# A change to a kernel

A Trainium2 kernel in Tile for eight cores. Each change is traced through the code before it is run; then its result is given, and at the end why.

## The inputs

From the reference program:

~~~python
D_MODEL = 1024
BATCH = 1
SEQ = 1024
DEPTH = 1
CHUNK = 64
HEAD_DIM = 64
A_HEADS = 4
A_LEFT_CHUNKS = 8
A_MAX_REL = 128
B_HEADS = 4
C_HEADS = 4
IDX_HEADS = 4
IDX_DIM = 64
TOPK_MAX = 256
N_BRANCH = 3
MIX_W = 256
D_FF = 2816
CONV_W = 3
Q_BLOCK = 128
ROPE_THETA = 10000.0
EPS = 1e-6
NEG = -1e30
COL_SIZES = (MIX_W, MIX_W, MIX_W,
             MIX_W, MIX_W, MIX_W, B_HEADS,
             MIX_W, HEAD_DIM, HEAD_DIM,
             IDX_HEADS * IDX_DIM, IDX_DIM, IDX_HEADS,
             N_BRANCH * D_MODEL)
N_IN = sum(COL_SIZES)
kernel_name = "hybrid_streaming_encoder"
_drawn_inputs = setup_float32
def setup_float32(seed: int = 0) -> dict:
    key = jax.random.key(0)
    ks = jax.random.split(key, 16)
    f32 = jnp.float32
    nrm = lambda k, shape, s: jax.random.normal(k, shape, f32) * s
    return {
        'x': nrm(ks[0], (BATCH, SEQ, D_MODEL), 1.0),
        'c': nrm(ks[1], (BATCH, D_MODEL), 1.0),
        'w_ada': nrm(ks[2], (DEPTH, D_MODEL, 6 * D_MODEL), D_MODEL ** -0.5),
        'b_ada': nrm(ks[3], (DEPTH, 6 * D_MODEL), 0.01),
        'norm_g': 1.0 + nrm(ks[4], (DEPTH, 4, D_MODEL), 0.05),
        'w_in': nrm(ks[5], (DEPTH, D_MODEL, N_IN), D_MODEL ** -0.5),
        'b_gate': nrm(ks[6], (DEPTH, N_BRANCH, D_MODEL), 0.01),
        'rel_table': nrm(ks[7], (DEPTH, A_HEADS, 2 * A_MAX_REL + 1), 0.2),
        'b_forget': jax.random.uniform(ks[8], (DEPTH, B_HEADS), f32, 1.0, 4.0),
        'w_branch': nrm(ks[9], (DEPTH, N_BRANCH, MIX_W, D_MODEL), MIX_W ** -0.5),
        'w_out': nrm(ks[10], (DEPTH, D_MODEL, D_MODEL), D_MODEL ** -0.5),
        'w_up': nrm(ks[11], (DEPTH, D_MODEL, 2 * D_FF), D_MODEL ** -0.5),
        'conv_w': nrm(ks[12], (DEPTH, CONV_W, D_FF), CONV_W ** -0.5),
        'conv_b': nrm(ks[13], (DEPTH, D_FF), 0.01),
        'w_down': nrm(ks[14], (DEPTH, D_FF, D_MODEL), D_FF ** -0.5),
    }
def setup_float32(seed=0):
    import zlib
    import numpy as np
    out = dict(_drawn_inputs(seed))
    spreads = {}
    factors = {'b_ada': 2.851, 'b_gate': 28.165, 'rel_table': 4.098, 'conv_b': 8.0}
    for name, (base, spread) in spreads.items():
        noise = np.random.default_rng([zlib.crc32(name.encode()), seed]).standard_normal(out[name].shape)
        drawn = base * np.exp(spread * noise) if base else spread * noise
        out[name] = __import__('jax').numpy.asarray(drawn.astype(out[name].dtype))
    for name, factor in factors.items():
        out[name] = (out[name] * factor).astype(out[name].dtype)
    return out
def setup_inputs():
    return {k: jnp.asarray(v).astype(jnp.bfloat16) for k, v in setup_float32(0).items()}
~~~

## The kernel

This version passes the check below. Parts that the changes do not touch are left out, as marked.

~~~python
import numpy as np
import ml_dtypes
from concourse import mybir
import concourse.bass as bass
BF = mybir.dt.bfloat16
F16 = mybir.dt.float16
F32 = mybir.dt.float32
AL = mybir.AluOpType
AF = mybir.ActivationFunctionType
AX = mybir.AxisListType
G8 = [list(range(8))]
NEG = -1e30
NIT = 13
def input_shard_spec():
    return {}
def _consts():
    bf = ml_dtypes.bfloat16
    ident = np.eye(128, dtype=np.float32)
    anti = ident[::-1].copy()
    cb = np.concatenate([ident, anti, np.ones((128, 128), np.float32)], 1).astype(bf)
    tri = np.triu(np.ones((128, 128), np.float32))
    pw = np.tile((2.0 ** -np.arange(0, 32)).astype(np.float32)[None], (128, 1))
# ... lines 23 to 42 left out
    ang = np.tile((pos[:, None] * inv[None]).T, (4, 1))
# ... lines 44 to 60 left out
def kernel(tc, ins, outs):
# ... lines 62 to 69 left out
    dscr = nc.dram_tensor("d_scr", [512], BF)
    pid = nc.sync.partition_id()
    isb = pid // 4
    colh = pid * 64 + isb * 512
    x_d = ins["x"][0]
    win = ins["w_in"][0].rearrange("(k p) n -> p k n", p=128)
    wad = ins["w_ada"][0].rearrange("(k p) n -> p k n", p=128)
    wup = ins["w_up"][0].rearrange("(k p) n -> p k n", p=128)
    wdn = ins["w_down"][0].rearrange("(k p) n -> p k n", p=128)
    wbr = ins["w_branch"][0].rearrange("b (k p) n -> p (b k) n", p=128)
    wou = ins["w_out"][0].rearrange("(k p) n -> p k n", p=128)
    def pool(fn, **kw):
        cm = fn(**kw)
        return cm, cm.__enter__()
    cP, P = pool(tc.sbuf_pool, name="per", bufs=1)
    cZ, ZP = pool(tc.sbuf_pool, name="zone", bufs=1)
    TAGS = {"mT": "a2k", "x1b": "a2k", "yo0": "ysb0", "yo1": "ysb1", "gT": "tg", "hm": "tz", "F": "tz2", "yc": "tz2"}
    def T(shape, dt, name):
        return P.tile(shape, dt, name=name, tag=TAGS.get(name, name))
    def Z(kb, shape, dt, name):
        return ZP.tile(shape, dt, name=name, tag=name, offset=int(kb * 1024))
    cPS, PS = pool(tc.psum_pool, name="psb", bufs=2)
    cPB, PB = pool(tc.psum_pool, name="pss", bufs=4)
    def big(dt=F32, n=1024):
        return PS.tile([128, n], dt, name="big")
    def sml(dt=F32, n=512):
        return PB.tile([128, n], dt, name="sml")
    mm = nc.tensor.matmul
    V = nc.vector
    S = nc.scalar
    g = nc.gpsimd
    SYNC = mybir.DependencyInfo(mybir.DependencyClass.Sync, mybir.DependencyReason.DATA)
    issued = []
    hold = []
    def ld(out, src, nbytes, win_=1 << 20):
        d = nc.sync.dma_start(out=out, in_=src)
        acc = 0
        for i_, b_ in reversed(issued):
            acc += b_
            if acc >= win_:
                tc.add_manual_dep(d.ins, i_.name, SYNC, reason="pace")
                break
        if hold:
            tc.add_manual_dep(d.ins, hold.pop().ins.name, SYNC, reason="pace")
        issued.append((d.ins, nbytes))
        return d
    cMS = tc.manual_schedule()
    cMS.__enter__()
    MB = 1 << 20
# ... lines 119 to 123 left out
    ld(cb[:], cb_d[:, :], 98304)
    ident = cb[:, 0:128]
    anti = cb[:, 128:256]
    onesb = cb[:, 256:384]
    wa1 = Z(32, [128, 8, 256], BF, "wa1")
    ld(wa1[:], wad[:, :, bass.ds(pid * 256, 256)], MB // 2)
    xo = T([128, 1024], BF, "xo")
    ld(xo[:], x_d[bass.ds(pid * 128, 128), :], MB // 4)
    relr = T([1, 257], BF, "relr")
    ld(relr[:], ins["rel_table"][0][bass.ds(pid % 4, 1), :], 514)
    cso = Z(141, [128, 384], F16, "cso")
    wC = Z(44, [128, 8, 712], BF, "wC")
    ld(cso[:], cso_d[bass.ds(pid, 1), :, :].rearrange("a p f -> (a p) f"), 98304, 700000)
    for k in range(0, 4, 2):
        ld(wC[:, k:k + 2, :], win[:, k:k + 2, 1536:2248], 364544, 1500000)
    qcT = T([128, 4, 128], BF, "qcT")
    qiT = T([64, 4, 128], BF, "qiT")
    kvo = T([128, 256], BF, "kvo")
    kvall = Z(88, [128, 8, 256], BF, "kvall")
    kcT = kvall[64:128, :, 0:128]
    kiT = kvall[0:64, :, 0:128]
    lfo = T([128, 8], BF, "lfo")
    lfall = T([128, 8, 8], BF, "lfall")
    lq = T([128, 8], F32, "lq")
    fb32 = T([128, 4], F32, "fb32")
    zk = Z(8, [128, 128], F16, "zk")
    tk1 = Z(9, [128, 128], F16, "tk1")
    tk2 = Z(10, [128, 128], F16, "tk2")
    wi = T([128, 4], F32, "wi")
    zq = Z(4, [128, 512], F16, "zq")
    dw = T([128, 4, 128], BF, "dw")
    tq1 = Z(5, [128, 512], F16, "tq1")
    tq2 = Z(6, [128, 512], F16, "tq2")
    qTa = Z(60, [128, 1024], BF, "qTa")
    kTa = Z(62, [128, 1024], BF, "kTa")
    vh = T([128, 8, 65], BF, "vh")
    drow = T([1, 256], BF, "drow")
    d32 = T([1, 2], F32, "d32")
    drz = T([1, 256], BF, "drz")
    F = T([128, 256], BF, "F")
    V.memset(drz[:], 0.0)
    V.memset(kvo[:, 192:256], 1.0)
    g.memset(qTa[64:96, :], 0.0)
    g.memset(qTa[96:128, :], 1.0)
    g.memset(kTa[64:128, :], 0.0)
# ... lines 169 to 173 left out
    S.activation(out=dum[:, 0:1], in_=mhalf[:, 0:1], func=AF.Tanh)
    P1T = T([128, 88], F32, "P1T")
    p = sml(BF, 1024)
    nc.tensor.transpose(p[:, 0:88], P1[:], ident[0:88, 0:88])
    V.tensor_copy(out=P1T[:], in_=p[:, 0:88])
    ngT, cT, baT = P1T[:, 0:32], P1T[:, 32:40], P1T[:, 40:88]
    cth = T([128, 8], F32, "cth")
    S.activation(out=cth[:], in_=cT, func=AF.Tanh, scale=0.5)
    cact = T([128, 8], BF, "cact")
    ch = T([128, 8], F32, "ch")
    V.tensor_scalar(out=ch[:], in0=cT, scalar1=0.5, scalar2=None, op0=AL.mult)
    V.scalar_tensor_tensor(out=cact[:], in0=cth[:], scalar=1.0, in1=ch[:], op0=AL.add, op1=AL.mult)
    m1 = T([128, 2], F32, "m1")
    p = sml()
    for i in range(7):
        mm(p[:, 0:384], lhsT=ident, rhs=cb[:], start=i == 0, stop=i == 6)
    p = sml()
    for f in range(2):
        for k in range(8):
            mm(p[:, f:f + 1], lhsT=wa1[:, k, f * 128:f * 128 + 128], rhs=cact[:, k:k + 1], start=k == 0, stop=k == 7)
    V.tensor_copy(out=m1[:], in_=p[:, 0:2])
    p = sml()
    for i in range(14):
        mm(p[:, 0:256], lhsT=wa1[:, i % 8, 0:128], rhs=wa1[:, i % 8, :], start=i == 0, stop=i == 13)
    def gather(dst, srcap, pat="R p f -> S p R f", kind="repeat"):
        with tc.collective(replica_groups=G8, shared_outs=[dst], sems=1) as cc:
            (rv,) = cc.sems
            n = cc.remote_dma_broadcast_einops(dst, srcap, remote_sem=rv, **{kind: pat})
            cc.wait_inc(rv, n, acquire=[dst])
    def rstd(out, src, n):
        V.tensor_scalar(out=out, in0=src, scalar1=1.0 / 1024, scalar2=1e-6, op0=AL.mult, op1=AL.add)
        g.tensor_tensor(out=out, in0=out, in1=mhalf[:, 0:n], op=AL.pow)
# ... lines 206 to 210 left out
    xn = Z(0, [128, 1024], BF, "xn")
    with tc.collective(replica_groups=G8, shared_outs=[M1[:]], sems=1) as cc:
        n_ = cc.remote_dma_broadcast_einops(M1[:], m1[:], remote_sem=cc.sems[0], repeat="R p f -> S p R f")
        hold.append(S.activation(out=jq[:], in_=xo[:], func=AF.Square, accum_out=s0[:, 0:1]))
        for k in range(4, 8, 2):
            ld(wC[:, k:k + 2, :], win[:, k:k + 2, 1536:2248], 364544, 1500000)
        rotm = cso[:, 256:384]
        bfo = T([128, 4], BF, "bfo")
        ld(bfo[:], ins["b_forget"][0:1, :].to_broadcast([128, 4]), 1024)
        bg3 = T([3, 128], BF, "bg3")
        ld(bg3[:], ins["b_gate"][0].flatten()[bass.ds(pid * 384, 384)].rearrange("(a f) -> a f", a=3), 768)
        P2 = T([88, 128], BF, "P2")
        fl = T([128, 16], F32, "fl")
        ld(fl[:], fl_d[bass.ds(pid, 1), :, :].rearrange("a p f -> (a p) f"), 8192)
        rstd(s0[:, 1:2], s0[:, 0:1], 1)
        V.tensor_scalar(out=xn[:], in0=xo[:], scalar1=s0[:, 1:2], scalar2=None, op0=AL.mult)
        cc.wait_inc(cc.sems[0], n_, acquire=[M1[:]])
    M1f = M1[:].rearrange("p r f -> p (r f)")
    V.tensor_tensor(out=b1[:], in0=M1f[:, 0:8], in1=baT[:, 0:8], op=AL.add)
    V.tensor_tensor(out=a1[:], in0=M1f[:, 8:16], in1=baT[:, 8:16], op=AL.add)
    V.scalar_tensor_tensor(out=a1[:], in0=a1[:], scalar=1.0, in1=ngT[:, 0:8], op0=AL.add, op1=AL.mult)
    hTo = T([128, 8, 128], BF, "hTo")
    hTh = [Z(16, [128, 8, 512], BF, "hTh0"), Z(24, [128, 8, 512], BF, "hTh1")]
    for q4 in range(4):
        p = sml(BF, 1024)
        for e in range(2):
            k = q4 * 2 + e
            nc.tensor.transpose(p[:, e * 128:e * 128 + 128], xn[:, k * 128:k * 128 + 128], ident)
        for e in range(2):
            k = q4 * 2 + e
            if q4 % 2 == 0:
                S.activation(out=hTo[:, k, :], in_=p[:, e * 128:e * 128 + 128], func=AF.Identity, scale=a1[:, k:k + 1], bias=b1[:, k:k + 1])
            else:
                V.tensor_scalar(out=hTo[:, k, :], in0=p[:, e * 128:e * 128 + 128], scalar1=a1[:, k:k + 1], scalar2=b1[:, k:k + 1], op0=AL.mult, op1=AL.add)
    def qrope(w):
        ws_ = slice(w * 256, w * 256 + 256)
        V.tensor_tensor(out=v2(tq1[:, ws_]), in0=v2(zq[:, ws_]), in1=b2_(cso[:, 0:128]), op=AL.mult)
        p = sml()
        mm(p[:, 0:256], lhsT=rotm, rhs=zq[:, ws_], start=True, stop=True)
        V.tensor_tensor(out=v2(tq2[:, ws_]), in0=v2(p[:, 0:256]), in1=b2_(cso[:, 128:256]), op=AL.mult)
        dst = (qiT, qcT)[w]
        for hf in range(2):
            dv = dst[w * 64:w * 64 + 64].rearrange("p (g e) s -> p g e s", e=2)[:, :, hf, :]
            sl = slice(hf * 64, hf * 64 + 64)
            V.tensor_tensor(out=dv, in0=v2(tq1[sl, ws_]), in1=v2(tq2[sl, ws_]), op=AL.add)
    b2_ = lambda a: a.rearrange("p (g s) -> p g s", g=1).to_broadcast([128, 2, 128])
    v2 = lambda a: a.rearrange("p (g s) -> p g s", g=2)
    with tc.collective(replica_groups=G8, shared_outs=[hTh[0][:], hTh[1][:], kvall[:], lfall[:]], sems=4) as cc:
        def hsend(hf):
            return cc.remote_dma_broadcast_einops(hTh[hf][:], hTo[:, hf * 4:hf * 4 + 4, :].rearrange("p k s -> p (k s)"), remote_sem=cc.sems[hf], repeat="R p f -> S p R f")
        ns = [hsend(0)]
        p = sml()
        pk_ = p[:, 0:128]
        p2_ = sml()
        for k in range(8):
            mm(pk_[0:64, :], lhsT=wC[:, k, 644:708], rhs=hTo[:, k, :], start=k == 0, stop=k == 7, tile_position=(0, 0))
        for k in range(8):
            mm(pk_[64:128, :], lhsT=wC[:, k, 260:324], rhs=hTo[:, k, :], start=k == 0, stop=k == 7, tile_position=(0, 64))
        for k in range(8):
            mm(p2_[:, 0:64], lhsT=hTo[:, k, :], rhs=wC[:, k, 324:388], start=k == 0, stop=k == 7)
        for c0 in (0, 708):
            o_ = 64 if c0 == 0 else 68
            for k in range(8):
                mm(p2_[:, o_:o_ + 4], lhsT=hTo[:, k, :], rhs=wC[:, k, c0:c0 + 4], start=k == 0, stop=k == 7)
        S.activation(out=zk[:], in_=pk_, func=AF.Copy)
        p = sml()
        mm(p[:, 0:128], lhsT=rotm, rhs=zk[:], start=True, stop=True)
        V.tensor_tensor(out=tk1[:], in0=zk[:], in1=cso[:, 0:128], op=AL.mult)
        S.activation(out=kvo[:, 128:192], in_=p2_[:, 0:64], func=AF.Copy)
        S.activation(out=wi[:], in_=p2_[:, 68:72], func=AF.Copy, scale=1.0 / 32)
        V.tensor_tensor(out=tk2[:], in0=p[:, 0:128], in1=cso[:, 128:256], op=AL.mult)
        kadd = V.tensor_tensor(out=kvo[:, 0:128], in0=tk1[:], in1=tk2[:], op=AL.add)
        nkv = cc.remote_dma_broadcast_einops(kvall[:], kvo[:], remote_sem=cc.sems[2], repeat="R p f -> S p R f")
        ns.append(hsend(1))
        V.tensor_copy(out=d32[:, 0:1], in_=relr[:, 256:257])
        V.tensor_scalar(out=drow[:, 0:256], in0=relr[:, 1:257], scalar1=d32[:, 0:1], scalar2=None, op0=AL.subtract)
        def qproj(w):
            p = sml()
            for gi, c0 in (((0, 388), (1, 516)) if w == 0 else ((0, 4), (1, 132))):
                for k in range(8):
                    mm(p[:, gi * 128:gi * 128 + 128], lhsT=wC[:, k, c0:c0 + 128], rhs=hTo[:, k, :], start=k == 0, stop=k == 7)
            S.activation(out=zq[:, w * 256:w * 256 + 256], in_=p[:, 0:256], func=AF.Copy, scale=1.0 if w == 0 else 0.125)
        qproj(0)
        qrope(0)
        V.tensor_tensor(out=fb32[:], in0=p2_[:, 64:68], in1=bfo[:], op=AL.add)
        S.activation(out=lq[:, 0:4], in_=fb32[:], func=AF.Abs)
        S.activation(out=lq[:, 0:4], in_=lq[:, 0:4], func=AF.Exp, scale=-1.0)
        S.activation(out=lq[:, 0:4], in_=lq[:, 0:4], func=AF.Ln, bias=1.0)
        V.scalar_tensor_tensor(out=lq[:, 4:8], in0=fb32[:], scalar=0.0, in1=lq[:, 0:4], op0=AL.min, op1=AL.subtract)
        V.tensor_copy(out=lfo[:, 0:4], in_=lq[:, 4:8])
        V.tensor_tensor(out=lfo[:, 4:8], in0=lq[:, 4:8], in1=lfo[:, 0:4], op=AL.subtract)
        for h in range(4):
            V.tensor_scalar(out=dw[:, h, :], in0=ident, scalar1=wi[:, h:h + 1], scalar2=None, op0=AL.mult)
        qproj(1)
        qrope(1)
        p = sml()
        for i in range(8):
            mm(p[:], lhsT=hTo[:, i % 8, :], rhs=wC[:, i % 8, 4:516], start=i == 0, stop=i == 7)
        cc.wait_inc(cc.sems[2], nkv, acquire=[kvall[:]])
        nlf = cc.remote_dma_broadcast_einops(lfall[:], lfo[:], remote_sem=cc.sems[3], repeat="R p f -> S p R f")
        for hf in range(2):
            cc.wait_inc(cc.sems[hf], ns[hf], acquire=[hTh[hf][:]])
        cc.wait_inc(cc.sems[3], nlf, acquire=[lfall[:]])
    hold.append(kadd)
    adm = T([128, 1024], BF, "adm")
    ld(adm[:], adm_d[bass.ds(pid, 1), :, :].rearrange("a p f -> (a p) f"), MB // 4)
    wqk = Z(142, [128, 8, 128], BF, "wqk")
    ld(wqk[:, :, 0:64], win[:, :, bass.ds(colh, 64)], MB // 4)
    ld(wqk[:, :, 64:128], win[:, :, bass.ds(colh + 256, 64)], MB // 4)
    ld(dscr[256:512].rearrange("(a f) -> a f", a=1), drz[:], 0)
    ld(dscr[0:256].rearrange("(a f) -> a f", a=1), drow[:], 0)
    ld(F[:], bass.AP(tensor=dscr, offset=0, ap=[[1, 128], [1, 256]]), 65536)
    bm = Z(56, [128, 2048], BF, "bm")
    ld(bm[:], bm_d[bass.ds(isb, 1), :, :].rearrange("a p f -> (a p) f"), MB // 2)
    ws = Z(144, [128, 8, 64], BF, "ws")
    ld(ws[:], win[:, :, bass.ds(colh + 512, 64)], MB // 4)
    cf = T([128, 288], F32, "cf")
    ld(cf[:], cf_d[:, :], 147456)
    tri, onesf, pw2 = cf[:, 0:128], cf[:, 128:256], cf[:, 256:288]
    wgl = Z(98, [128, 8, 384], BF, "wgl")
    for k in range(0, 8, 4):
        ld(wgl[:, k:k + 4, :], win[:, k:k + 4, bass.ds(pid * 384 + 2248, 384)], 393216)
    ld(P2[0:22, :], ins["conv_b"][0].rearrange("(k p) -> k p", p=128), 5632)
    ld(P2[22:88, :], ins["conv_w"][0].rearrange("a (k p) -> (a k) p", p=128), 16896)
    wa2 = Z(36, [128, 8, 512], BF, "wa2")
    for k in range(0, 8, 4):
        ld(wa2[:, k:k + 4, :], wad[:, k:k + 4, bass.ds(pid * 512 + 2048, 512)], MB // 2)
    hv = [t_[:].rearrange("p r (k s) -> p r k s", k=4) for t_ in hTh]
    def hT(k, r0, nr):
        return hv[k // 4][:, r0:r0 + nr, k % 4, :]
    def vproj(t):
        p = sml()
        for e in range(4):
            for k in range(8):
                mm(p[:, e * 64:e * 64 + 64], lhsT=hT(k, t + e, 1)[:, 0, :], rhs=ws[:, k, :], start=k == 0, stop=k == 7)
        S.activation(out=vh[:, t:t + 4, 0:64], in_=p[:, 0:256].rearrange("p (e f) -> p e f", e=4), func=AF.Copy)
    rl = Z(0, [128, 4, 1024], BF, "rl")
    def idx(hp, n):
        if n == 0:
            p = big()
            pv = p[:].rearrange("p (e f) -> p e f", e=2)
            ps = [pv[:, 0, :], pv[:, 1, :]]
        else:
            ps = [sml()[:], sml()[:]]
        for e in range(2):
            mm(ps[e], lhsT=qiT[:, hp * 2 + e, :], rhs=kiT[:, n * 4:n * 4 + 4, :], start=True, stop=True)
        o = rl[:, hp * 2:hp * 2 + 2, n * 512:n * 512 + 512]
        for o_, i_ in ([(o, pv)] if n == 0 else [(o[:, 0, :], ps[0]), (o[:, 1, :], ps[1])]):
            if hp == 0:
                S.activation(out=o_, in_=i_, func=AF.Relu)
            else:
                V.tensor_scalar(out=o_, in0=i_, scalar1=0.0, scalar2=None, op0=AL.max)
    idx(0, 0)
    idx(1, 0)
    idx(0, 1)
    idx(1, 1)
    st = T([128, 4], F32, "st")
    mb = T([128, 2], BF, "mb")
    sc = Z(77, [128, 1024], BF, "sc")
    ck = Z(79, [128, 1024], BF, "ck")
    gt = Z(81, [128, 1024], BF, "gt")
    eq = Z(83, [128, 1024], BF, "eq")
    ms = Z(85, [128, 1024], BF, "ms")
    W = T([128, 32], F32, "W")
    f1 = T([128, 8, 4], F32, "f1")
    lf = T([128, 8], F32, "lf")
    pf = T([128, 8], F32, "pf")
    def forget1():
        g.tensor_tensor(out=f1[:], in0=lfall[:, :, 0:4], in1=lfall[:, :, 4:8], op=AL.add)
        g.tensor_tensor(out=f1[:], in0=f1[:], in1=fl[:, 4:8].rearrange("p (a f) -> p a f", a=1).to_broadcast([128, 8, 4]), op=AL.mult)
        g.tensor_tensor(out=f1[:, :, 0:2], in0=f1[:, :, 0:2], in1=f1[:, :, 2:4], op=AL.add)
        g.tensor_tensor(out=lf[:], in0=f1[:, :, 0], in1=f1[:, :, 1], op=AL.add)
    def forget2a():
        V.tensor_tensor_scan(out=pf[:], data0=onesb[:, 0:1].to_broadcast([128, 8]), data1=lf[:], initial=0.0, op0=AL.mult, op1=AL.add)
    forget1()
    forget2a()
    for n in range(2):
        sl = slice(n * 512, n * 512 + 512)
        p = sml()
        for h in range(4):
            mm(p[:], lhsT=dw[:, h, :], rhs=rl[:, h, sl], start=h == 0, stop=h == 3)
        S.activation(out=ck[:, sl], in_=p[:], func=AF.Copy)
        V.tensor_reduce(out=st[:, n:n + 1], in_=ck[:, sl], axis=AX.X, op=AL.max, apply_absolute_value=True)
        if n == 0:
            V.tensor_tensor(out=sc[:, sl], in0=ck[:, sl], in1=adm[:, sl], op=AL.add)
    V.tensor_tensor(out=st[:, 2:3], in0=st[:, 0:1], in1=st[:, 1:2], op=AL.max)
    V.tensor_scalar(out=mb[:, 0:1], in0=st[:, 2:3], scalar1=1.02, scalar2=1e-30, op0=AL.mult, op1=AL.add)
    V.tensor_tensor(out=W[:], in0=pw2, in1=mb[:, 0:1].to_broadcast([128, 32]), op=AL.mult)
    V.tensor_tensor(out=sc[:, sl], in0=ck[:, sl], in1=adm[:, sl], op=AL.add)
    BM, BMT = bm[:, 0:1024], bm[:, 1024:2048]
# ... lines 401 to 410 left out
    jab = Z(48, [128, 1024], BF, "jab")
    tg8 = T([128, 8, 384], BF, "tg")
    tg = tg8[:].rearrange("p r (f s) -> p (r f) s", f=3)
    tgl = Z(92, [128, 8, 384], BF, "tgl")
    bgT = T([128, 3], F32, "bgT")
    def qkproj(n):
        p = sml()
        for k in range(8):
            mm(p[:], lhsT=wqk[:, k, :], rhs=hT(k, n * 4, 4), start=k == 0, stop=k == 7)
        S.activation(out=qTa[0:64, n * 512:n * 512 + 512], in_=p[0:64, :], func=AF.Copy, scale=0.125)
        S.activation(out=kTa[0:64, n * 512:n * 512 + 512], in_=p[64:128, :], func=AF.Copy)
    def forget2():
        p = sml()
        mm(p[:, 0:8], lhsT=tri, rhs=lf[:], start=True, stop=False)
        mm(p[:, 0:8], lhsT=onesf, rhs=pf[:], start=False, stop=True)
        S.activation(out=ncum[:], in_=p[:, 0:8], func=AF.Copy)
        for c in range(3):
            g.tensor_copy(out=c3[:, c, :], in_=ncum[:])
            if c < 2:
                g.tensor_tensor(out=ncum[:], in0=ncum[:], in1=c3[:, c, :], op=AL.subtract)
    def forget3():
        for n in range(2):
            p = sml()
            for t in range(4):
                mm(p[96:99, t * 128:t * 128 + 128], lhsT=c3[:, :, n * 4 + t], rhs=ident, start=True, stop=True, tile_position=(0, 96))
            S.activation(out=kTa[96:99, n * 512:n * 512 + 512], in_=p[96:99, :], func=AF.Copy)
    def bias1():
        p = sml()
        mm(p[:, 0:256], lhsT=anti, rhs=F[:], start=True, stop=True)
        S.activation(out=tz[:], in_=p[:, 0:256], func=AF.Copy, scale=fl[:, 0:1])
        g.tensor_tensor(out=BMT[:, 0:256], in0=BMT[:, 0:256], in1=tz[:], op=AL.add)
    def bias2():
        p = sml(BF, 1024)
        for dl in range(2):
            nc.tensor.transpose(p[:, (1 - dl) * 128:(2 - dl) * 128], tz[:, dl * 128:dl * 128 + 128], ident)
        S.activation(out=tz2[:], in_=p[:, 0:256], func=AF.Copy)
        g.tensor_tensor(out=BM[:, 768:1024], in0=BM[:, 768:1024], in1=tz2[:], op=AL.add)
    def pass1(i):
        w = (i + 1) * 128
        p = big()
        o = (7 - i) * 128
        for n in range(0, w, 512):
            e = min(w, n + 512)
            bs = [(a0, a1) for a0, a1 in ((n, min(e, (i - 3) * 128)), (max(n, (i - 1) * 128), e)) if a1 > a0]
            mm(p[:, n:e], lhsT=qTa[:, i * 128:i * 128 + 128], rhs=kTa[:, n:e], start=True, stop=not bs)
            for q_, (a0, a1) in enumerate(bs):
                mm(p[:, a0:a1], lhsT=ident, rhs=BM[:, o + a0:o + a1], start=False, stop=q_ == len(bs) - 1)
        S.activation(out=abs_[i % 4][:, 0:w], in_=p[:, 0:w], func=AF.Copy)
    def pmax(i):
        w = (i + 1) * 128
        V.tensor_scalar(out=jab[:, 0:w], in0=abs_[i % 4][:, 0:w], scalar1=1.0, scalar2=None, op0=AL.mult, op1=AL.max, accum_out=maxf[:, i:i + 1])
    def negrow(n):
        sl = slice(n * 4, n * 4 + 4)
        V.tensor_scalar(out=negm[:, sl], in0=maxf[:, sl], scalar1=-1.0, scalar2=None, op0=AL.mult)
        p = sml()
        for i in range(4):
            mm(p[64:65, i * 128:i * 128 + 128], lhsT=negm[:, n * 4 + i:n * 4 + i + 1], rhs=ident, start=True, stop=True, tile_position=(0, 64))
        S.activation(out=qTa[64:65, n * 512:n * 512 + 512], in_=p[64:65, :], func=AF.Copy)
    PT = {}
    PTO = [64 * 1024]
    def pass2(j):
        w = (8 - j) * 128
        p = big()
        for n in range(0, w, 512):
            e = min(w, n + 512)
            bs = [(a0, a1) for a0, a1 in ((n, min(e, 256)), (max(n, 512), e)) if a1 > a0]
            mm(p[:, n:e], lhsT=kTa[:, j * 128:j * 128 + 128], rhs=qTa[:, j * 128 + n:j * 128 + e], start=True, stop=not bs)
            for q_, (a0, a1) in enumerate(bs):
                mm(p[:, a0:a1], lhsT=ident, rhs=BMT[:, a0:a1], start=False, stop=q_ == len(bs) - 1)
        pt = Z(PTO[0] / 1024, [128, w], BF, "PT%d" % j)
        PTO[0] += w * 2
        S.activation(out=pt[:], in_=p[:, 0:w], func=AF.Exp)
        PT[j] = pt
    def gates(fc, eng=g):
        for n in range(2):
            p = sml()
            for k in range(8):
                mm(p[:], lhsT=wgl[:, k, fc * 128:fc * 128 + 128], rhs=hT(k, n * 4, 4), start=k == 0, stop=k == 7)
            tv = tgl[:, n * 4:n * 4 + 4, fc * 128:fc * 128 + 128]
            S.activation(out=tv, in_=p[:].rearrange("p (s f) -> p s f", s=4), func=AF.Tanh, scale=0.5, bias=bgT[:, fc:fc + 1])
            if eng is None:
                continue
            eng.tensor_scalar(out=tv, in0=tv, scalar1=1.0, scalar2=None, op0=AL.add)
    def gbias():
        p = sml(BF, 1024)
        nc.tensor.transpose(p[:, 0:3], bg3[0:3, :], ident[0:3, 0:3])
        S.activation(out=bgT[:], in_=p[:, 0:3], func=AF.Copy, scale=0.5)
    m2 = T([128, 4], F32, "m2")
    def m2mm():
        p = sml()
        for f in range(4):
            for k in range(8):
                mm(p[:, f:f + 1], lhsT=wa2[:, k, f * 128:f * 128 + 128], rhs=cact[:, k:k + 1], start=k == 0, stop=k == 7)
        S.activation(out=m2[:], in_=p[:, 0:4], func=AF.Copy)
    def wbload():
        w = Z(136, [128, 6, 1024], BF, "wb")
        for k in range(0, 6, 2):
            ld(w[:, k:k + 2, :], wbr[:, k:k + 2, :], MB // 2)
        return w
    def woload():
        w = Z(120, [128, 8, 1024], BF, "wo")
        for k in range(0, 8, 2):
            ld(w[:, k:k + 2, :], wou[:, k:k + 2, :], MB // 2)
        return w
# ... lines 515 to 517 left out
    V.memset(tt[:, 0:1], 0.0)
    yab = T([128, 8, 64], BF, "yab")
    rc = T([128, 8], F32, "rc")
    pvs = []
    def abpv():
        for hf in range(2):
            p = sml()
            pv = p[:, 0:260].rearrange("p (i d) -> p i d", i=4)
            for i in range(4):
                I = hf * 4 + i
                for j in range(I + 1):
                    mm(pv[:, i, :], lhsT=PT[j][:, (I - j) * 128:(I - j) * 128 + 128], rhs=vh[:, j, :], start=j == 0, stop=j == I)
            pvs.append(pv)
    late = {}
    def fill(i):
        if i == 0:
            qkproj(0)
            forget2()
            bias1()
            qkproj(1)
            bias2()
            forget3()
            for q_ in range(4):
                pass1(q_)
            vproj(0)
            vproj(4)
            late["wo"] = woload()
            late["wb"] = wbload()
        elif i == 5:
            pmax(0)
            pmax(1)
            pass1(4)
            pass1(5)
        elif i == 6:
            pmax(2)
            pmax(3)
            pass1(6)
            pass1(7)
            negrow(0)
            gbias()
            m2mm()
            gates(0)
        elif i == 8:
            pmax(4)
            pmax(5)
            gates(1)
        elif i == 9:
            pmax(6)
            pmax(7)
            negrow(1)
            for j in range(5):
                pass2(j)
    for i in range(NIT):
        V.tensor_scalar(out=ck[:], in0=sc[:], scalar1=tt[:, i:i + 1], scalar2=None, op0=AL.is_ge, op1=AL.add, accum_out=cn[:, i:i + 1])
        V.tensor_scalar(out=dd[:, i:i + 1], in0=cn[:, i:i + 1], scalar1=255.5, scalar2=W[:, i:i + 1], op0=AL.is_ge, op1=AL.mult)
        V.scalar_tensor_tensor(out=tt[:, i + 1:i + 2], in0=dd[:, i:i + 1], scalar=W[:, i + 1:i + 2], in1=tt[:, i:i + 1], op0=AL.subtract, op1=AL.add)
        fill(i)
    wb, wo = late["wb"], late["wo"]
    lohi = T([128, 4], F32, "lohi")
    rem = T([128, 1], F32, "rem")
    V.tensor_tensor(out=lohi[:, 0:1], in0=tt[:, NIT:NIT + 1], in1=W[:, NIT:NIT + 1], op=AL.subtract)
    V.tensor_tensor(out=lohi[:, 1:2], in0=tt[:, NIT:NIT + 1], in1=W[:, NIT:NIT + 1], op=AL.add)
    V.tensor_scalar(out=ck[:], in0=sc[:], scalar1=lohi[:, 0:1], scalar2=None, op0=AL.is_ge, op1=AL.add, accum_out=lohi[:, 2:3])
    for j in range(5, 8):
        pass2(j)
    gates(2, None)
    pre = Z(44, [128, 1024], F16, "pre")
    V.scalar_tensor_tensor(out=eq[:], in0=sc[:], scalar=lohi[:, 1:2], in1=ck[:], op0=AL.is_lt, op1=AL.mult, accum_out=lohi[:, 3:4])
    V.tensor_tensor(out=rem[:], in0=lohi[:, 3:4], in1=lohi[:, 2:3], op=AL.subtract)
    V.tensor_scalar(out=rem[:], in0=rem[:], scalar1=256.5, scalar2=None, op0=AL.add)
    V.tensor_tensor_scan(out=pre[:], data0=onesb[:, 0:1].to_broadcast([128, 1024]), data1=eq[:], initial=0.0, op0=AL.mult, op1=AL.add)
    V.tensor_scalar(out=gt[:], in0=pre[:], scalar1=rem[:, 0:1], scalar2=None, op0=AL.is_gt)
    V.tensor_tensor(out=eq[:], in0=eq[:], in1=gt[:], op=AL.mult)
    V.tensor_tensor(out=ck[:], in0=ck[:], in1=eq[:], op=AL.subtract)
    V.tensor_scalar(out=ms[:], in0=ck[:], scalar1=1.0, scalar2=-NEG, op0=AL.subtract, op1=AL.mult)
    for n in range(2):
        tv = tgl[:, n * 4:n * 4 + 4, 256:384]
        V.tensor_scalar(out=tv, in0=tv, scalar1=1.0, scalar2=None, op0=AL.add)
    fcols = [(c, min(512, 2816 - c)) for c in range(0, 2816, 512)]
    wz = 0.0
    wus = {}
    for part in (2816, 0):
        for c0, cw in fcols:
            w = Z(wz, [128, 8, cw], BF, "wu%d" % int(wz))
            for k in range(0, 8, 4):
                ld(w[:, k:k + 4, :], wup[:, k:k + 4, part + c0:part + c0 + cw], cw * 1024)
            wus[part + c0] = w
            wz += cw / 64
    M2 = T([128, 8, 4], F32, "M2")
    with tc.collective(replica_groups=G8, shared_outs=[tg8[:], M2[:]], sems=2) as cc:
        n0_ = cc.remote_dma_broadcast_einops(M2[:], m2[:], remote_sem=cc.sems[0], repeat="R p f -> S p R f")
        n1_ = cc.remote_dma_broadcast_einops(tg8[:], tgl[:], remote_sem=cc.sems[1], rearrange="R p S f -> S p R f")
        cc.wait_inc(cc.sems[0], n0_, acquire=[M2[:]])
        cc.wait_inc(cc.sems[1], n1_, acquire=[tg8[:]])
    ya2 = T([128, 8, 64], BF, "ya2")
    nm = T([128, 4], F32, "nm")
    rcc = T([128, 4], F32, "rcc")
    yc = T([128, 4, 64], BF, "yc")
    pcs = [Z(104 + 2 * h, [128, 1024], BF, "pc%d" % h) for h in range(4)]
    pts = [Z(112 + 2 * h, [128, 1024], BF, "ptc%d" % h) for h in range(4)]
    def catt(h):
        p = big()
        for n in range(2):
            mm(p[:, n * 512:n * 512 + 512], lhsT=qcT[64:128, h, :], rhs=kcT[:, n * 4:n * 4 + 4, :], start=True, stop=False)
            mm(p[:, n * 512:n * 512 + 512], lhsT=ident, rhs=ms[:, n * 512:n * 512 + 512], start=False, stop=True)
        V.tensor_reduce(out=nm[:, h:h + 1], in_=p[:], axis=AX.X, op=AL.max, negate=True)
        S.activation(out=pcs[h][:], in_=p[:], func=AF.Exp, bias=nm[:, h:h + 1])
    def ctr(h):
        p = sml(BF, 1024)
        for j in range(8):
            nc.tensor.transpose(p[:, j * 128:j * 128 + 128], pcs[h][:, j * 128:j * 128 + 128], ident)
        if h == 2:
            S.activation(out=pts[h][:], in_=p[:], func=AF.Copy)
        else:
            V.tensor_copy(out=pts[h][:], in_=p[:])
    yT = T([128, 6, 128], BF, "yT")
    def cpv(hp):
        p = sml()
        pv = p[:, 0:130].rearrange("p (i d) -> p i d", i=2)
        for e in range(2):
            h = hp * 2 + e
            for j in range(8):
                mm(pv[:, e, :], lhsT=pts[h][:, j * 128:j * 128 + 128], rhs=kvall[:, j, 128:193], start=j == 0, stop=j == 7)
        V.reciprocal(out=rcc[:, hp * 2:hp * 2 + 2], in_=pv[:, :, 64])
        V.tensor_tensor(out=yc[:, hp * 2:hp * 2 + 2, :], in0=pv[:, :, 0:64], in1=rcc[:, hp * 2:hp * 2 + 2].rearrange("p (i a) -> p i a", a=1).to_broadcast([128, 2, 64]), op=AL.mult)
    def cyt(hp):
        p = sml(BF, 1024)
        nc.tensor.transpose(p[:, 0:128], yc[:, hp * 2:hp * 2 + 2, :].rearrange("p h d -> p (h d)"), ident)
        V.tensor_copy(out=yT[:, 4 + hp, :], in_=p[:, 0:128])
    prs = T([128, 8, 128], BF, "prs")
    ysb = [T([128, 512], BF, "ysb0"), T([128, 512], BF, "ysb1")]
    pt_ = T([128, 512], BF, "pt_")
    def bprod(b, half):
        p = sml()
        for f in range(4):
            d = half * 4 + f
            for k in range(2):
                mm(p[:, f * 128:f * 128 + 128], lhsT=wb[:, b * 2 + k, d * 128:d * 128 + 128], rhs=yT[:, b * 2 + k, :], start=k == 0, stop=k == 1)
        return p
    def abranch(half):
        pv = prs[:, half * 4:half * 4 + 4, :].rearrange("p f s -> p (f s)")
        for b in range(2):
            p = bprod(b, half)
            tgv = tg[:, b * 8 + half * 4:b * 8 + half * 4 + 4, :].rearrange("p f s -> p (f s)")
            S.activation(out=ysb[b][:], in_=p[:], func=AF.Copy)
            V.tensor_tensor(out=pv if b == 0 else pt_[:], in0=tgv, in1=ysb[b][:], op=AL.mult)
        V.tensor_tensor(out=pv, in0=pv, in1=pt_[:], op=AL.add)
    Gb = T([128, 2, 1024], BF, "Gb")
    P2T = T([128, 88], F32, "P2T")
    def gbc(w):
        p = big()
        for k in range(8):
            mm(p[:, k * 128:k * 128 + 128], lhsT=G12[:, w * 8 + k:w * 8 + k + 1].to_broadcast([128, 128]), rhs=ident, start=True, stop=True)
        S.activation(out=Gb[:, w, :], in_=p[:], func=AF.Copy)
    catt(0)
    catt(1)
    abpv()
    ctr(0)
    catt(2)
    for hf in range(2):
        pv = pvs[hf]
        V.reciprocal(out=rc[:, hf * 4:hf * 4 + 4], in_=pv[:, :, 64])
        V.tensor_tensor(out=yab[:, hf * 4:hf * 4 + 4, :], in0=pv[:, :, 0:64], in1=rc[:, hf * 4:hf * 4 + 4].rearrange("p (i a) -> p i a", a=1).to_broadcast([128, 4, 64]), op=AL.mult)
    gather(ya2[:], yab[:], "R p S f -> S p R f", "rearrange")
    M2f = M2[:].rearrange("p r f -> p (r f)")
    mod2 = T([128, 32], F32, "mod2")
    g.tensor_tensor(out=mod2[:], in0=M2f, in1=baT[:, 16:48], op=AL.add)
    G12 = T([128, 16], BF, "G12")
    g.tensor_tensor(out=G12[:, 0:8], in0=mod2[:, 0:8], in1=ngT[:, 8:16], op=AL.mult)
    g.tensor_scalar(out=G12[:, 0:8], in0=G12[:, 0:8], scalar1=0.5, scalar2=None, op0=AL.mult)
    g.tensor_tensor(out=G12[:, 8:16], in0=mod2[:, 24:32], in1=ngT[:, 24:32], op=AL.mult)
    a2 = T([128, 8], F32, "a2")
    g.tensor_tensor(out=a2[:], in0=mod2[:, 16:24], in1=ngT[:, 16:24], op=AL.mult)
    g.tensor_tensor(out=a2[:], in0=a2[:], in1=ngT[:, 16:24], op=AL.add)
    b2 = mod2[:, 8:16]
    ctr(1)
    catt(3)
# ... lines 695 to 697 left out
    for k in range(4):
        nc.tensor.transpose(p[:, k * 128:k * 128 + 128], yf[:, k * 128:k * 128 + 128], ident)
    S.activation(out=yT[:, 0:4, :].rearrange("p k s -> p (k s)"), in_=p[:, 0:512], func=AF.Copy)
    ctr(2)
# ... lines 702 to 707 left out
    p = sml(BF, 1024)
    nc.tensor.transpose(p[:, 0:88], P2[:], ident[0:88, 0:88])
    S.activation(out=P2T[:], in_=p[:, 0:88], func=AF.Copy)
    cyt(1)
    S.activation(out=dum[:, 1:2], in_=mhalf[:, 0:1], func=AF.Gelu_apprx_tanh)
# ... lines 713 to 717 left out
        V.tensor_tensor(out=mv, in0=tgv, in1=p[:], op=AL.mult)
        V.tensor_tensor(out=mv, in0=mv, in1=prs[:, half * 4:half * 4 + 4, :].rearrange("p f s -> p (f s)"), op=AL.add)
# ... lines 720 to 732 left out
    def rs(col):
        V.tensor_scalar(out=s2[:, col + 2:col + 3], in0=s2[:, col:col + 1], scalar1=s2[:, col + 1:col + 2], scalar2=1e-6, op0=AL.add, op1=AL.add)
        g.tensor_tensor(out=s2[:, col + 2:col + 3], in0=s2[:, col + 2:col + 3], in1=mhalf[:, 0:1], op=AL.pow)
        return s2[:, col + 2:col + 3]
    def norm2(pys, scale, w):
        S.activation(out=jq[:, hs_[0]], in_=pys[0][:], func=AF.Square, scale=scale, accum_out=s2[:, 0:1])
        S.activation(out=jq[:, hs_[1]], in_=pys[1][:], func=AF.Square, scale=scale, accum_out=s2[:, 1:2])
        V.tensor_tensor(out=yG[:, hs_[0]], in0=pys[0][:], in1=Gb[:, w, hs_[0]], op=AL.mult)
        r = rs(0)
        V.tensor_tensor(out=yG[:, hs_[1]], in0=pys[1][:], in1=Gb[:, w, hs_[1]], op=AL.mult)
        return r
# ... lines 744 to 748 left out
        V.scalar_tensor_tensor(out=x1[:, hs_[n]], in0=yG[:, hs_[n]], scalar=r, in1=xo[:, hs_[n]], op0=AL.mult, op1=AL.add)
        S.activation(out=jq[:, hs_[n]], in_=x1[:, hs_[n]], func=AF.Square, scale=1.0 / 32, accum_out=s2[:, 4 + n:5 + n])
    r2 = rs(4)
    V.tensor_scalar(out=x1b[:, hs_[0]], in0=x1[:, hs_[0]], scalar1=r2, scalar2=None, op0=AL.mult)
    S.activation(out=x1b[:, hs_[1]], in_=x1[:, hs_[1]], func=AF.Copy, scale=r2)
    h2T = T([128, 8, 130], BF, "h2T")
    for k0, k1 in ((0, 4), (4, 7), (7, 8)):
        p = sml(BF, 1024)
        for k in range(k0, k1):
            nc.tensor.transpose(p[:, (k - k0) * 128:(k - k0) * 128 + 128], x1b[:, k * 128:k * 128 + 128], ident)
        for k in range(k0, k1):
            pk = p[:, (k - k0) * 128:(k - k0) * 128 + 128]
# ... lines 761 to 765 left out
    V.tensor_copy(out=hl[:].rearrange("p (k c) -> p k c", c=2), in_=h2T[:, :, 128:130])
# ... lines 767 to 777 left out
    for c0, cw in fcols:
        w = wus[2816 + c0]
        nf = cw // 128
        p = PB.tile([128, 512], F32, name="pf_")
# ... lines 782 to 784 left out
        S.activation(out=gT[:, c0 // 128:c0 // 128 + nf, :].rearrange("p f s -> p (f s)"), in_=p[:, 0:cw], func=AF.Copy)
# ... lines 786 to 788 left out
    V.tensor_tensor(out=hm[:], in0=hall[:], in1=fl[:, 8:16].rearrange("p (r a) -> p r a", a=1).to_broadcast([128, 8, 16]), op=AL.mult)
    hs = T([128, 16], F32, "hs")
    V.tensor_reduce(out=hs[:], in_=hm[:].rearrange("p r f -> p f r"), axis=AX.X, op=AL.add)
    V.tensor_copy(out=h2T[:, :, 0:2], in_=hs[:].rearrange("p (k c) -> p k c", c=2))
    pys = [PS.tile([128, 512], F32, name="py_") for n in range(2)]
    cvs = {}
    def wdown(fs, ns=(0, 1)):
        for f in fs:
            for n in ns:
                mm(pys[n][:], lhsT=uT[:, f, :], rhs=wd[:, f, n * 512:n * 512 + 512], start=f == 0, stop=f == 21)
    def gelu(ci, eng):
        c0, cw = fcols[ci]
        nf = cw // 128
        gl = Z(142 + (ci % 2), [128, 4, 128], BF, "gl%d" % ci)
        S.activation(out=gl[:, 0:nf, :], in_=cvs[ci][:, 0:nf, :], func=AF.Gelu_apprx_tanh)
        eng.tensor_tensor(out=uT[:, c0 // 128:c0 // 128 + nf, :], in0=gl[:, 0:nf, :], in1=gT[:, c0 // 128:c0 // 128 + nf, :], op=AL.mult)
    for ci, (c0, cw) in enumerate(fcols):
# ... lines 806 to 811 left out
        for f in range(nf):
            p = PB.tile([128, 512], F32, name="pf_")
# ... lines 814 to 837 left out
        V.scalar_tensor_tensor(out=yo[:], in0=yG[:, hs_[n]], scalar=r, in1=x1[:, hs_[n]], op0=AL.mult, op1=AL.add)
        yos.append(yo)
    with tc.collective(replica_groups=G8, shared_outs=[fin[:]], sems=2) as cc:
        ns = [cc.remote_dma_broadcast_einops(fin[:, n, :, :], yos[n][:], remote_sem=cc.sems[n], repeat="R p f -> S p R f") for n in range(2)]
        for n in range(2):
            cc.wait_inc(cc.sems[n], ns[n], acquire=[fin[:, n, :, :]])
    for n in range(2):
        nc.sync.dma_start(out=ov[:, :, hs_[n]], in_=fin[:, n, :, :])
# ... lines 846 to 848 left out
~~~

## The check

Each version is built for the chip and then run in the instruction-level simulator with its race detector on. The run must end, and the outputs must be finite and agree with the reference within bounds. A version can fail by a data race, a semaphore race, a deadlock, NaN or inf, wrong values, a read of memory that it has not written, or a refusal by the build. The simulator fills memory that was never written with NaN and refuses most reads of bytes that still belong to an earlier tile. Tile gives a tile its slot at its first write; tiles of one tag take their slots in the order in which the code first writes them, while other ready work may be reordered; a deadlock over slots is found when the kernel is built.

## Change 1, to the kernel above

~~~diff
--- before.py
+++ after.py
@@ -150,10 +150,10 @@
     tk1 = Z(9, [128, 128], F16, "tk1")
     tk2 = Z(10, [128, 128], F16, "tk2")
     wi = T([128, 4], F32, "wi")
-    zq = Z(4, [128, 512], F16, "zq")
+    zq = Z(11, [128, 512], F16, "zq")
     dw = T([128, 4, 128], BF, "dw")
-    tq1 = Z(5, [128, 512], F16, "tq1")
-    tq2 = Z(6, [128, 512], F16, "tq2")
+    tq1 = Z(12, [128, 512], F16, "tq1")
+    tq2 = Z(13, [128, 512], F16, "tq2")
     qTa = Z(60, [128, 1024], BF, "qTa")
     kTa = Z(62, [128, 1024], BF, "kTa")
     vh = T([128, 8, 65], BF, "vh")
@@ -280,6 +280,7 @@
         S.activation(out=wi[:], in_=p2_[:, 68:72], func=AF.Copy, scale=1.0 / 32)
         V.tensor_tensor(out=tk2[:], in0=p[:, 0:128], in1=cso[:, 128:256], op=AL.mult)
         kadd = V.tensor_tensor(out=kvo[:, 0:128], in0=tk1[:], in1=tk2[:], op=AL.add)
+        V.tensor_tensor(out=fb32[:], in0=p2_[:, 64:68], in1=bfo[:], op=AL.add)
         nkv = cc.remote_dma_broadcast_einops(kvall[:], kvo[:], remote_sem=cc.sems[2], repeat="R p f -> S p R f")
         ns.append(hsend(1))
         V.tensor_copy(out=d32[:, 0:1], in_=relr[:, 256:257])
@@ -291,21 +292,19 @@
                     mm(p[:, gi * 128:gi * 128 + 128], lhsT=wC[:, k, c0:c0 + 128], rhs=hTo[:, k, :], start=k == 0, stop=k == 7)
             S.activation(out=zq[:, w * 256:w * 256 + 256], in_=p[:, 0:256], func=AF.Copy, scale=1.0 if w == 0 else 0.125)
         qproj(0)
-        qrope(0)
-        V.tensor_tensor(out=fb32[:], in0=p2_[:, 64:68], in1=bfo[:], op=AL.add)
         S.activation(out=lq[:, 0:4], in_=fb32[:], func=AF.Abs)
         S.activation(out=lq[:, 0:4], in_=lq[:, 0:4], func=AF.Exp, scale=-1.0)
         S.activation(out=lq[:, 0:4], in_=lq[:, 0:4], func=AF.Ln, bias=1.0)
+        qrope(0)
+        for h in range(4):
+            V.tensor_scalar(out=dw[:, h, :], in0=ident, scalar1=wi[:, h:h + 1], scalar2=None, op0=AL.mult)
         V.scalar_tensor_tensor(out=lq[:, 4:8], in0=fb32[:], scalar=0.0, in1=lq[:, 0:4], op0=AL.min, op1=AL.subtract)
         V.tensor_copy(out=lfo[:, 0:4], in_=lq[:, 4:8])
         V.tensor_tensor(out=lfo[:, 4:8], in0=lq[:, 4:8], in1=lfo[:, 0:4], op=AL.subtract)
-        for h in range(4):
-            V.tensor_scalar(out=dw[:, h, :], in0=ident, scalar1=wi[:, h:h + 1], scalar2=None, op0=AL.mult)
         qproj(1)
-        qrope(1)
-        p = sml()
-        for i in range(8):
-            mm(p[:], lhsT=hTo[:, i % 8, :], rhs=wC[:, i % 8, 4:516], start=i == 0, stop=i == 7)
+        p = sml()
+        for i in range(4):
+            mm(p[:], lhsT=hTo[:, i % 8, :], rhs=wC[:, i % 8, 4:516], start=i == 0, stop=i == 3)
         cc.wait_inc(cc.sems[2], nkv, acquire=[kvall[:]])
         nlf = cc.remote_dma_broadcast_einops(lfall[:], lfo[:], remote_sem=cc.sems[3], repeat="R p f -> S p R f")
         for hf in range(2):
@@ -314,6 +313,9 @@
     hold.append(kadd)
     adm = T([128, 1024], BF, "adm")
     ld(adm[:], adm_d[bass.ds(pid, 1), :, :].rearrange("a p f -> (a p) f"), MB // 4)
+    wgl = Z(98, [128, 8, 384], BF, "wgl")
+    for k in range(0, 8, 4):
+        ld(wgl[:, k:k + 4, :], win[:, k:k + 4, bass.ds(pid * 384 + 2248, 384)], 393216)
     wqk = Z(142, [128, 8, 128], BF, "wqk")
     ld(wqk[:, :, 0:64], win[:, :, bass.ds(colh, 64)], MB // 4)
     ld(wqk[:, :, 64:128], win[:, :, bass.ds(colh + 256, 64)], MB // 4)
@@ -327,9 +329,6 @@
     cf = T([128, 288], F32, "cf")
     ld(cf[:], cf_d[:, :], 147456)
     tri, onesf, pw2 = cf[:, 0:128], cf[:, 128:256], cf[:, 256:288]
-    wgl = Z(98, [128, 8, 384], BF, "wgl")
-    for k in range(0, 8, 4):
-        ld(wgl[:, k:k + 4, :], win[:, k:k + 4, bass.ds(pid * 384 + 2248, 384)], 393216)
     ld(P2[0:22, :], ins["conv_b"][0].rearrange("(k p) -> k p", p=128), 5632)
     ld(P2[22:88, :], ins["conv_w"][0].rearrange("a (k p) -> (a k) p", p=128), 16896)
     wa2 = Z(36, [128, 8, 512], BF, "wa2")
@@ -364,6 +363,7 @@
     idx(1, 0)
     idx(0, 1)
     idx(1, 1)
+    qrope(1)
     st = T([128, 4], F32, "st")
     mb = T([128, 2], BF, "mb")
     sc = Z(77, [128, 1024], BF, "sc")
@@ -481,8 +481,8 @@
         PTO[0] += w * 2
         S.activation(out=pt[:], in_=p[:, 0:w], func=AF.Exp)
         PT[j] = pt
-    def gates(fc, eng=g):
-        for n in range(2):
+    def gates(fc, ns_=(0, 1), eng=g):
+        for n in ns_:
             p = sml()
             for k in range(8):
                 mm(p[:], lhsT=wgl[:, k, fc * 128:fc * 128 + 128], rhs=hT(k, n * 4, 4), start=k == 0, stop=k == 7)
@@ -531,6 +531,8 @@
     late = {}
     def fill(i):
         if i == 0:
+            gbias()
+            gates(0, (0,))
             qkproj(0)
             forget2()
             bias1()
@@ -554,13 +556,10 @@
             pass1(6)
             pass1(7)
             negrow(0)
-            gbias()
-            m2mm()
-            gates(0)
+            gates(0, (1,))
         elif i == 8:
             pmax(4)
             pmax(5)
-            gates(1)
         elif i == 9:
             pmax(6)
             pmax(7)
@@ -580,7 +579,10 @@
     V.tensor_scalar(out=ck[:], in0=sc[:], scalar1=lohi[:, 0:1], scalar2=None, op0=AL.is_ge, op1=AL.add, accum_out=lohi[:, 2:3])
     for j in range(5, 8):
         pass2(j)
-    gates(2, None)
+    gates(1, (0,))
+    abpv()
+    gates(1, (1,))
+    m2mm()
     pre = Z(44, [128, 1024], F16, "pre")
     V.scalar_tensor_tensor(out=eq[:], in0=sc[:], scalar=lohi[:, 1:2], in1=ck[:], op0=AL.is_lt, op1=AL.mult, accum_out=lohi[:, 3:4])
     V.tensor_tensor(out=rem[:], in0=lohi[:, 3:4], in1=lohi[:, 2:3], op=AL.subtract)
@@ -590,25 +592,10 @@
     V.tensor_tensor(out=eq[:], in0=eq[:], in1=gt[:], op=AL.mult)
     V.tensor_tensor(out=ck[:], in0=ck[:], in1=eq[:], op=AL.subtract)
     V.tensor_scalar(out=ms[:], in0=ck[:], scalar1=1.0, scalar2=-NEG, op0=AL.subtract, op1=AL.mult)
-    for n in range(2):
-        tv = tgl[:, n * 4:n * 4 + 4, 256:384]
-        V.tensor_scalar(out=tv, in0=tv, scalar1=1.0, scalar2=None, op0=AL.add)
-    fcols = [(c, min(512, 2816 - c)) for c in range(0, 2816, 512)]
-    wz = 0.0
-    wus = {}
-    for part in (2816, 0):
-        for c0, cw in fcols:
-            w = Z(wz, [128, 8, cw], BF, "wu%d" % int(wz))
-            for k in range(0, 8, 4):
-                ld(w[:, k:k + 4, :], wup[:, k:k + 4, part + c0:part + c0 + cw], cw * 1024)
-            wus[part + c0] = w
-            wz += cw / 64
-    M2 = T([128, 8, 4], F32, "M2")
-    with tc.collective(replica_groups=G8, shared_outs=[tg8[:], M2[:]], sems=2) as cc:
-        n0_ = cc.remote_dma_broadcast_einops(M2[:], m2[:], remote_sem=cc.sems[0], repeat="R p f -> S p R f")
-        n1_ = cc.remote_dma_broadcast_einops(tg8[:], tgl[:], remote_sem=cc.sems[1], rearrange="R p S f -> S p R f")
-        cc.wait_inc(cc.sems[0], n0_, acquire=[M2[:]])
-        cc.wait_inc(cc.sems[1], n1_, acquire=[tg8[:]])
+    for hf in range(2):
+        pv = pvs[hf]
+        V.reciprocal(out=rc[:, hf * 4:hf * 4 + 4], in_=pv[:, :, 64])
+        V.tensor_tensor(out=yab[:, hf * 4:hf * 4 + 4, :], in0=pv[:, :, 0:64], in1=rc[:, hf * 4:hf * 4 + 4].rearrange("p (i a) -> p i a", a=1).to_broadcast([128, 4, 64]), op=AL.mult)
     ya2 = T([128, 8, 64], BF, "ya2")
     nm = T([128, 4], F32, "nm")
     rcc = T([128, 4], F32, "rcc")
@@ -662,6 +649,7 @@
             S.activation(out=ysb[b][:], in_=p[:], func=AF.Copy)
             V.tensor_tensor(out=pv if b == 0 else pt_[:], in0=tgv, in1=ysb[b][:], op=AL.mult)
         V.tensor_tensor(out=pv, in0=pv, in1=pt_[:], op=AL.add)
+    M2 = T([128, 8, 4], F32, "M2")
     Gb = T([128, 2, 1024], BF, "Gb")
     P2T = T([128, 88], F32, "P2T")
     def gbc(w):
@@ -671,14 +659,26 @@
         S.activation(out=Gb[:, w, :], in_=p[:], func=AF.Copy)
     catt(0)
     catt(1)
-    abpv()
+    gates(2, (0,), V)
     ctr(0)
     catt(2)
-    for hf in range(2):
-        pv = pvs[hf]
-        V.reciprocal(out=rc[:, hf * 4:hf * 4 + 4], in_=pv[:, :, 64])
-        V.tensor_tensor(out=yab[:, hf * 4:hf * 4 + 4, :], in0=pv[:, :, 0:64], in1=rc[:, hf * 4:hf * 4 + 4].rearrange("p (i a) -> p i a", a=1).to_broadcast([128, 4, 64]), op=AL.mult)
+    gates(2, (1,), V)
+    fcols = [(c, min(512, 2816 - c)) for c in range(0, 2816, 512)]
+    wz = 0.0
+    wus = {}
+    for part in (2816, 0):
+        for c0, cw in fcols:
+            w = Z(wz, [128, 8, cw], BF, "wu%d" % int(wz))
+            for k in range(0, 8, 4):
+                ld(w[:, k:k + 4, :], wup[:, k:k + 4, part + c0:part + c0 + cw], cw * 1024)
+            wus[part + c0] = w
+            wz += cw / 64
     gather(ya2[:], yab[:], "R p S f -> S p R f", "rearrange")
+    with tc.collective(replica_groups=G8, shared_outs=[tg8[:], M2[:]], sems=2) as cc:
+        n0_ = cc.remote_dma_broadcast_einops(M2[:], m2[:], remote_sem=cc.sems[0], repeat="R p f -> S p R f")
+        n1_ = cc.remote_dma_broadcast_einops(tg8[:], tgl[:], remote_sem=cc.sems[1], rearrange="R p S f -> S p R f")
+        cc.wait_inc(cc.sems[0], n0_, acquire=[M2[:]])
+        cc.wait_inc(cc.sems[1], n1_, acquire=[tg8[:]])
     M2f = M2[:].rearrange("p r f -> p (r f)")
     mod2 = T([128, 32], F32, "mod2")
     g.tensor_tensor(out=mod2[:], in0=M2f, in1=baT[:, 16:48], op=AL.add)
~~~

### Trace

1. Hunks in order.
 - Zone offsets: `zq` 4 to 11, `tq1` 5 to 12, `tq2` 6 to 13 (KiB, 1 KiB each).
 - `fb32` add moved up, before the `kvall` send; it reads PSUM `p2_` and `bfo`.
 - Abs/Exp/Ln go before `qrope(0)`, the `dw` loop before the `lq[:, 4:8]` op; `qrope(1)` leaves this block; the dummy matmul has 4 trips.
 - `wgl` load moved up, directly behind `adm`.
 - `qrope(1)` now follows the four `idx` calls.
 - `gates` gains `ns_`; `fill(0)` gains `gbias` and `gates(0, (0,))`; `fill(6)` keeps `gates(0, (1,))` and loses `gbias`, `m2mm`; `fill(8)` loses `gates(1)`.
 - After `pass2(7)`: `gates(1, (0,))`, `abpv`, `gates(1, (1,))`, `m2mm`.
 - The late V add on `tgl` is removed; `wu` loads and the `tg8`/`M2` collective move down; `rc`/`yab` move up; `M2` is created later.
 - `gates(2, ...)` is split around `ctr(0)`/`catt(2)` on V; then the `wu` loads, gather of `yab`, collective of `tg8`.

2. Zone bytes for the moved tiles. `zk`, `tk1`, `tk2` take 256 bytes each from 8, 9 and 10 KiB. `zq` is 512 × 2 = 1024 bytes, so 11 to 12; `tq1` 12 to 13; `tq2` 13 to 14. `hTh0` starts at 16, `xn` ends at 2. No printed tile alive then holds 11 to 14. The lines at 119-123 and 206-210 are left out, so an unseen tile there cannot be checked.

3. Is the move enough for the delayed `qrope(1)`? `rl` is 4 × 1024 × 2 = 8192 bytes, so 0 to 8, and `idx` writes it before `qrope(1)` reads `zq[:, 256:512]`. At the old offset 4 those would be the same bytes; at 11 they are disjoint. The next printed tile over 11 to 14 is the `wu` tile at 8 to 16, written far later in the code.

4. Other operands of `qrope(1)`. It reads `cso` at 141 to 141.75. `wb`, 6 × 1024 × 2 = 12 KiB from 136, covers it, but `wbload` is called in `fill(0)`, after `qrope(1)`; `wqk` begins at 142. It writes `qcT[64:128]`, first read in `catt(0)`. The `idx` calls read `qiT`, written by `qrope(0)`. Its local `sl` does not leak into the later `sc` line that uses the outer `sl`.

5. `fb32`. The matmuls of `c0 = 0` write `p2_[:, 64:68]` above, so the add has its source. `bfo` was loaded before the M1 wait, paced by `hold`, which then contained the Square on ACT; that load does not wait for `kadd`. Can V stall for ever there? Not for that DMA, which depends on nothing behind the add. The Abs/Exp/Ln chain reads `fb32` after the add, and the `lq[:, 4:8]` op still follows Ln. `dw` reads `wi`, written by ACT earlier.

6. Dummy matmul: i = 0 start, i = 3 stop, one closed group into a bank nobody reads. `wC` is loaded for all k.

7. `wgl` load: 98 to 104 KiB (8 × 384 × 2 = 6144 bytes). `kvall` ends at 92, `tgl` covers 92 to 98, `pcs` starts at 104. No printed earlier tile is in the way. `hold.pop()` is consumed by the `adm` load, still first. Pacing names only earlier DMAs, so an earlier position adds no backward wait.

8. `fill(0)`: `gbias` transposes `bg3`, loaded before the M1 wait, and writes `bgT`, created before. `gates(0, (0,))` for n = 0 reads `hT(k, 0, 4)` and `wgl`, writes `tgl[:, 0:4, 0:128]` by ACT, then g adds 1. g reads and writes SBUF only, which respects the ban on GpSimd in PSUM. Trip `fill(6)` covers n = 1, `tgl[:, 4:8, 0:128]`.

9. Coverage of `tgl`: fc = 0 in fills 0 and 6; fc = 1 both halves after `pass2(7)`, default `eng=g`; fc = 2 both halves with V. Each of the six blocks gets Tanh and exactly one +1. The removed loop added 1 to fc = 2 only, previously called with `None`, so nothing is doubled or lost. The call `gates(2, (0,), V)` binds `ns_` then `eng` correctly.

10. PSUM slots. `sml` has 4 buffers. Around `abpv`: `gates(1, (0,))` takes a, `abpv` takes b and c, `gates(1, (1,))` takes d, `m2mm` waits for a, freed by the ACT Tanh. b and c are held until V performs reciprocal and multiply into `yab`. The next `sml`, in `gates(2, (0,))`, may wait for b. Does V need PE behind that point? V reaches `yab` after the `ms` chain, whose inputs are SBUF, and `abpv` precedes on PE. V's `nm` reduce comes after. No cycle: PE waits for V, V for PE work already issued.

11. `abpv` earlier: it reads `PT[0]` to `PT[7]`; `pass2(0..4)` run in fill 9 and 5 to 7 just before. `vh[:, j, 0:64]` comes from `vproj(0)` and `vproj(4)` in fill 0. The ones column at 64 must be set in left-out lines, which the change does not move. `PT` occupies 36 × 128 × 2 = 9216 bytes from 64 KiB.

12. `m2mm` reads `wa2` (36 to 44) and `cact`. `pre` begins at 44 and does not meet it. `m2` is written by ACT before the collective sends it.

13. `catt`/`gates(2)` interleave: PE does `catt(0)`, `catt(1)`, gates matmuls, `ctr(0)`. ACT does exp 0, exp 1, Tanh. V does reduce 0, reduce 1, the +1, then the `ctr(0)` copy. Each wait points to an earlier item of another queue. `big` has 2 buffers; `catt(2)` needs buffer 0, freed by exp 0.

14. The `wu` loads cover 0 to 88: 0, 8, 16, 24, 32 (8 KiB each), 40 (4), then 44, 52, 60, 68, 76, 84. They lie over `hTh` (16 to 32), still read by `gates(2, (1,))`; that call is now above the loads, so the order is right. The tile at 84 covers `ms` (85 to 87), still read by `catt(3)` below. Does that deadlock? The load must wait for `catt(3)`; PE reaches it through `ctr(1)`, which needs `pcs[1]`. Neither needs the gather or the collective, even if those are queued behind the load. The loads therefore finish.

15. Collective order: ya2 first, then `tg8`/`M2`. All eight cores run the same order. `ya2` and `M2` are new tiles; `tg8` shares its tag with `gT`, written only later. `M2f` and `mod2` follow the wait that acquires `M2`; `M2` is created before use. `yab` is written by V ahead of the gather. Each collective asks for its own `sems`, with its own `wait_inc` on the returned count: `rv`, `n`, and the pair `n0_`, `n1_`. Could a fast core's increment meet another collective's wait? Only if the builder handed one semaphore out twice without ordering; the printed lines do not show that, and the Trainium skill does not say.

16. Names: `fcols`, `wus` are defined before the later `wus[2816 + c0]`; `Gb`, `P2T` unchanged; `pv`, `hf`, `n` are rebound before their printed uses.

17. Weighing: the riskiest new access is `qrope(1)` reading `zq` after `rl` is written; `zq = Z(11, ...)` with `rl` at 0 to 8 KiB closes it. The `wu` loads over `hTh` are closed by their place after `gates(2, (1,), V)`. Residual doubt lies with unseen zone tiles and the swapped collectives. The forecast is a pass.

Verdict before the run: it passes the check (chance of passing: 85 in 100).

### Result

The version passed the check.

## Why change 1 passed

A near version deadlocked:

~~~text
concourse.bass_interp.DeadlockException: Deadlock detected!
Tile rl_405 (needed by I-409, InstActivation from kernel.py::359) is waiting for a slot of tag 'rl' (without tag= or offset=, a tile's tag is its name) of pool 'zone' (bufs=1); live tiles on the bytes of that tag's free slots: tq1_141, tq2_142, zq_139.
Tile sml_427 (needed by I-428, InstMatmult from kernel.py::249) is waiting for a slot of tag 'sml' (without tag= or offset=, a tile's tag is its name) of pool 'pss' (bufs=4); all of that tag's slots are held by sml_414, sml_415, sml_420, sml_421.
[cut]
~~~

From that version to this one:

~~~diff
--- before.py
+++ after.py
@@ -151,8 +151,8 @@
     tk2 = Z(10, [128, 128], F16, "tk2")
     wi = T([128, 4], F32, "wi")
-    zq = Z(4, [128, 512], F16, "zq")
+    zq = Z(11, [128, 512], F16, "zq")
     dw = T([128, 4, 128], BF, "dw")
-    tq1 = Z(5, [128, 512], F16, "tq1")
-    tq2 = Z(6, [128, 512], F16, "tq2")
+    tq1 = Z(12, [128, 512], F16, "tq1")
+    tq2 = Z(13, [128, 512], F16, "tq2")
     qTa = Z(60, [128, 1024], BF, "qTa")
     kTa = Z(62, [128, 1024], BF, "kTa")
~~~

The place most easily broken is `qrope(1)`, moved below `idx(0, 0)`, `idx(1, 0)`, `idx(0, 1)` and `idx(1, 1)`. Those calls write `rl = Z(0, [128, 4, 1024], BF, "rl")`, 8192 bytes a partition, 0 to 8 KiB. `qrope(1)` still has to read `zq` and write and read `tq1` and `tq2`. At 11, 12 and 13 KiB they lie outside `rl`.

In the near version they stood at 4, 5 and 6 KiB. Its message shows `rl_405`, needed by I-409, waiting while `tq1_141`, `tq2_142`, `zq_139` are live on its bytes. Those tiles are freed only after `qrope(1)`, whose matmul (likely I-428) waits for `sml_427`. All four slots are held by `sml_414`, `sml_415`, `sml_420`, `sml_421`, likely the two tiles each of `idx(0, 1)` and `idx(1, 1)`, which can be emptied only into `rl`. That closes the cycle.

The kernel before the change had the old offsets too, but ran `qrope(1)` before the first `idx`, so the last use of the three tiles preceded the first write of `rl`. The deciding rule, from the task's check and the message: a tile gets its bytes at its first write, and waits there while an earlier tile on them still has accesses to come.

On a chip. No chip run of this version is shown, and a pass in the simulator leaves that open.

The trace in hindsight. The forecast was right, and step 3 decided it: `rl` at 0 to 8, `zq` at 11. It speaks of shared bytes, where the near version's run shows a slot deadlock.

Step 5 is false in one clause: the `bfo` load is "paced by `hold`, which then contained the Square on ACT". The `wC[:, k:k + 2, :]` load for k = 4 pops that entry first, so `hold` is empty at the `bfo` load.

Steps 2, 3, 7 and 11 rest partly on left-out lines; step 15 left semaphore reuse open. The pass settles, for the simulator only, the doubts over unseen zone tiles and the swapped collectives.

To carry over. When a call is moved past the first write of another tile at a fixed zone offset, list every tile the call still uses and compare its bytes with that tile's; then see whether the moved call needs a PSUM slot that only the blocked tile's writers can free, or stands behind one of those writers on an engine whose order `manual_schedule` fixes.
